# A change to a kernel

A Trainium2 kernel in raw Bass. Each change is traced through the code before it is run; then its result is given, and at the end why.

## The inputs

From the reference program:

~~~python
D_MODEL = 2048
BATCH = 1
SEQ = 256
DEPTH = 1
POOL_WIDTH = D_MODEL // 2
POOL_WINDOWS = (2, 4, 8, 16)
N_POOL_GROUPS = len(POOL_WINDOWS)
POOL_GROUP = POOL_WIDTH // N_POOL_GROUPS
N_Q_HEADS = 16
N_KV_HEADS = 4
GROUP = N_Q_HEADS // N_KV_HEADS
HEAD_DIM = D_MODEL // N_Q_HEADS
NSA_WIDTH = N_Q_HEADS * HEAD_DIM
KV_WIDTH = N_KV_HEADS * HEAD_DIM
CMP_BLOCK = 32
CMP_STRIDE = 16
CMP_HIDDEN = 2 * HEAD_DIM
SEL_BLOCK = 64
N_SEL = 16
WINDOW = 512
Q_BLOCK = 128
ROPE_THETA = 10000.0
EPS = 1e-6
NEG = -1e30
FORCE = 1e6
N_BRANCHES = 2
IN_SPLITS = (POOL_WIDTH, POOL_WIDTH, NSA_WIDTH, KV_WIDTH, KV_WIDTH, KV_WIDTH, KV_WIDTH,
             KV_WIDTH, KV_WIDTH, NSA_WIDTH, 3 * N_Q_HEADS)
D_IN = sum(IN_SPLITS)
HEAD_DIM_2 = 128
N_HEADS_A = D_MODEL // 256
N_KV_A = max(1, N_HEADS_A // 4)
N_HEADS_B = D_MODEL // 256
GRID_W = 64
NA_ROWS = 8
NA_COLS = 16
ROPE_AXIS_DIM = HEAD_DIM_2 // 2
D_FF = -(-(8 * D_MODEL) // (3 * 256)) * 256
NORM_EPS = 1e-6
def setup_inputs(seed=0):
    out = dict(first_inputs(seed))
    for name, value in second_inputs(seed + 1).items():
        if name != "x":
            out[name + "_2"] = value
    return out
def setup_inputs(seed=0):
    import zlib
    import numpy as np
    out = dict(_drawn_inputs(seed))
    spreads = {}
    factors = {'cmp_pe_k': 8.0,
     'cmp_w1_k': 3.286,
     'cmp_w2_k': 3.148,
     'cmp_pe_v': 7.384,
     'b_merge': 8.0,
     'b_ada_2': 3.214,
     'norm1_w_2': 8.0,
     'q_norm_w_2': 8.0,
     'k_norm_w_2': 8.0,
     'nat_rpb_2': 8.0,
     'norm2_w_2': 3.652}
    for name, (base, spread) in spreads.items():
        noise = np.random.default_rng([zlib.crc32(name.encode()), seed]).standard_normal(out[name].shape)
        drawn = base * np.exp(spread * noise) if base else spread * noise
        out[name] = __import__('jax').numpy.asarray(drawn.astype(out[name].dtype))
    for name, factor in factors.items():
        out[name] = (out[name] * factor).astype(out[name].dtype)
    return out
~~~

## The kernel

This version passes the check below. Parts that the changes do not touch are left out, as marked.

~~~python
from contextlib import ExitStack, contextmanager
import numpy as np
import concourse.bass as bass
from concourse import mybir
ALU = mybir.AluOpType
ACT = mybir.ActivationFunctionType
AX = mybir.AxisListType
F32 = mybir.dt.float32
F32R = mybir.dt.float32r
P = 128
S = 256
TB = S // P
D = 2048
KT = D // P
NC = 512
TW = 1024
RING = 4
ADA_RING = 3
N_CONSTS = 9
EPS = 1e-6
# ... lines 21 to 27 left out
NQ, NKV = 16, 4
# ... lines 29 to 32 left out
GRID_W, NA_ROWS, NA_COLS = 64, 8, 16
ROWS = S // GRID_W
D_FF = -(-(8 * D) // (3 * 256)) * 256
FC = D_FF // NC
N_ADA = 6 * D // P
assert S // 64 <= 16 and S <= 512 and ROWS <= NA_ROWS
C_IN = 18
C_IN2 = 9
T_K = D // 256
T_H = T_K // 2
T_Q = T_K // 4
# ... lines 44 to 50 left out
T0, N_TILES = {}, 0
for _name, _n in PHASES:
    T0[_name] = N_TILES
    N_TILES += _n
CHUNKS = [
    ("kcvc", 2), ("ks", 1), ("kw", 1), ("vs", 1), ("cmp_k", 1), ("vw", 1), ("cmp_v", 1), ("gbr", 1),
    ("q01", 2), ("qup", 6), ("nsa", 12), ("merge1", 8),
    ("out1", 4), ("proj2", C_IN2), ("gates2", 8), ("merge2", 8), ("out2", 4),
    ("ff_first", 2), ("ff", 6 * (FC - 1)), ("ff_last", 4),
]
G0, _g = {}, 0
# ... lines 62 to 68 stand in the diff
    _a += _n * _c
    _k += _c
N_KEPT = _k
assert _a == 2 * N_ADA
class At:
    def __init__(self, base, per=0, i=None):
        self.base, self.per, self.i = base, per, i
    def __add__(self, k):
        return At(self.base + k, self.per, self.i)
    @property
    def n(self):
        return self.base if self.i is None else self.per * self.i + self.base
    def slot(self, ring):
        assert self.per % ring == 0
        return self.base % ring
    def lap(self, ring, scale):
        c = (self.base // ring + 1) * scale
        return c if self.i is None else (self.per // ring * scale) * self.i + c
class Count:
    def __init__(self, sem):
        self.sem, self.n, self.local = sem, 0, 0
# ... lines 90 to 101 left out
def build(nc, t):
    ctx = ExitStack()
    with ctx:
        K = 1024
        top = [ctx.enter_context(nc.sbuf_tensor("arena", [P, 212800 // 4], F32))]
        base = nc.sbuf_base - 212800
        base = (base + 31) // 32 * 32
        limit = base + 212700
        def at(name, off, shape, dt=F32):
            size = int(np.prod(shape[1:])) * 4
            assert base + off + size <= limit, (name, off + size)
            return nc.alloc_sbuf_tensor_at(name, shape, dt, offset=base + off)
        def sem(name):
            return ctx.enter_context(nc.semaphore(name))
# ... lines 116 to 121 left out
        def const(name, shape):
            r = at(name, o[0], shape)
            o[0] += (int(np.prod(shape[1:])) * 4 + 31) // 32 * 32
            return r
# ... lines 126 to 136 left out
        n2T_2 = const("n2T_2", [P, KT])
        peT = const("peT", [P, 2, CMP_BLOCK])
        b_adaT = const("b_adaT", [P, N_ADA])
        mod_part = const("mod_part", [P, 18])
# ... lines 141 to 147 stand in the diff
        sums = const("sums", [P, TB, 2, 4])
        inv_rms = const("inv_rms", [P, TB, 2])
        warm = const("warm", [P, 2])
        nmax = const("nmax", [P, 4])
# ... lines 152 to 159 left out
        ADA = 89 * K
        ada = at("ada", ADA, [P, ADA_RING, TW])
        cb = at("cb", ADA + 12 * K, [P, D])
# ... lines 163 to 166 left out
        g12 = at("g12", ADA, [P, 2, 4, NC])
        R = ADA + 20 * K
        SC = R + 72 * K
        proj = at("proj", R, [P, C_IN, TB, NC])
# ... lines 171 to 176 left out
        x1 = at("x1", R + 40 * K, [P, 4, TB, NC])
# ... lines 178 to 182 left out
        xw = at("xw", R + 56 * K, [P, 4, TB, NC])
        ya_hi = at("ya_hi", R, [P, 2, 4, S], F32R)
        yb_hi = at("yb_hi", R + 12 * K, [P, 2, 4, S], F32R)
        ya_lo = at("ya_lo", R + 56 * K, [P, 2, 4, S], F32R)
        yb_lo = at("yb_lo", R + 64 * K, [P, 2, 4, S], F32R)
# ... lines 188 to 193 stand in the diff
        f_act = at("f_act", R + 28 * K, [P, TB, NC])
        final_b = at("final_b", R + 32 * K, [P, 4, NC])
        xn = at("xn", SC, [P, 4, TB, NC])
        squares = at("squares", SC + 16 * K, [P, 2, NC])
        x0 = at("x0", R, [P, 4, TB, NC])
        ckT = at("ckT", SC, [P, 2, NKV, S])
# ... lines 200 to 228 left out
        ps = ctx.enter_context(nc.psum_tensor("ps", [P, 8, NC], F32))
# ... lines 230 to 234 left out
        acc_free = sem("acc_free")
        half_done, half_free = sem("half_done"), sem("half_free")
# ... lines 237 to 246 stand in the diff
        ck_ready, kb_sum, kb_hi_done, kb_ready = sem("ck_ready"), sem("kb_sum"), sem("kb_hi_done"), sem("kb_ready")
        hdn_ready, hdnT_done, hdnT_ready, w2_in = sem("hdn_ready"), sem("hdnT_done"), sem("hdnT_ready"), sem("w2_in")
        cmp_done, kc_roped, kcT_done, cmp_ready = sem("cmp_done"), sem("kc_roped"), sem("kcT_done"), sem("cmp_ready")
# ... lines 250 to 252 left out
        scale_in, x1_in, fin_in = sem("scale_in"), sem("x1_in"), sem("fin_in")
# ... lines 254 to 256 left out
        mod_ready, rows_turned, rows_ready = sem("mod_ready"), sem("rows_turned"), sem("rows_ready")
        rows_out, scale_rows, shift_rows, g_in = sem("rows_out"), sem("scale_rows"), sem("shift_rows"), sem("g_in")
        block_done, x_sum, xw_ready, sq_done = sem("block_done"), sem("x_sum"), sem("xw_ready"), sem("sq_done")
# ... lines 260 to 287 left out
        nsa = Attention("nsa", NKV, 2, 2 + 2 + 2 * 2 + 2 * 3)
        gqa = Attention("gqa", 2, 1, 2 + 4)
        na = Attention("na", 2, 1, 2 + 2 + 4)
        nsa.fill = (8, 1, 3, 4, 3, 2, 3)
        gqa.fill = (6, 2, 3, 3, 2)
        na.fill = (2, 2, 4, 4, 4)
        nsa.chunks, gqa.chunks, na.chunks = 3, 2, 2
# ... lines 295 to 302 left out
        for name, k in (("norm1", 8), ("pool", 4), ("merged1", 8), ("norm2", 8), ("merged2", 8), ("norm3", 8),
                        ("ff", 2 * FC)):
# ... lines 305 to 311 stand in the diff
        CH_NSA = 80
        def score(k, w):
# ... lines 314 to 325 left out
        def _(sp):
            ws = t["ws"]
            x_chunks = t["x"].rearrange("(b p) (c n) -> c p b n", b=TB, c=4)
            for k in range(RING):
                sp.dma_start(x0[:, k], x_chunks[k]).then_inc(x_in[k], 16)
# ... lines 331 to 346 left out
        def _(pool):
# ... lines 348 to 359 left out
            wa = t["wa"]
            def load_ada(k):
                pool.wait_ge(ada_used, (k + (1 - ADA_RING)).n)
                pool.dma_start(ada[:, k.slot(ADA_RING), :], wa[k.n]).then_inc(ada_landed[k.slot(ADA_RING)], 16)
# ... lines 364 to 374 left out
            def rows_store(n, a, b):
                pool.wait_ge(rows_ready, n)
                pool.dma_start(t["rows"][a:b].rearrange("a (k p) -> (a k) p", p=P), rowsT[0:(b - a) * KT, :])\
                    .then_inc(rows_out, 16)
            def row(n):
                return t["rows"][n].rearrange("(c n) -> c n", c=4).partition_broadcast(P)
            n = ADA_TURN["nsa"][0]
            def nsa_loads(i, at_i):
                for k in range(n):
                    load_ada(at_i(ADA0["nsa"] + ADA_RING + k))
                for c in range(2):
                    pool.wait_ge(gate_sum, 2 * i + c + 1)
                    pool.dma_start(bias_c[:], t["b_merge"][2 * i + c + 1].partition_broadcast(P)).then_inc(bias_c_in, 16)
# ... lines 388 to 395 left out
            pool.dma_start(scale_b[:], t["pool_scale"].partition_broadcast(P)).then_inc(scale_in, 16)
# ... lines 397 to 402 left out
            for c in range(4):
                gates_load(0, c, c + 1)
                if c == 0:
                    pool.wait_ge(bias_c_in, 16 * 9)
                    pool.dma_start(trig2[:], t["trig2"]).then_inc(trig2_in, 16)
                    pool.dma_start(qkn[:], t["qkn"].partition_broadcast(P)).then_inc(trig2_in, 16)
                for k in range(n):
                    load_ada(At(ADA0["merge1"] + ADA_RING + n * c + k))
                if c == 0:
                    rows_store(1, 0, 2)
                    pool.wait_ge(tile_used, T0["merge1"] + T_K + T_H)
# ... lines 414 to 416 left out
                if c == 1:
                    pool.wait_ge(rows_out, 16)
                    pool.dma_start(scale1_b[:], row(1)).then_inc(scale_rows, 16)
            pool.wait_ge(tile_used, T0["out1"])
# ... lines 421 to 429 stand in the diff
                    u = TB * g + tb
                    if u:
                        pool.wait_ge(bias_used, u)
                    for half in range(2):
# ... lines 434 to 441 left out
                        pool.wait_ge(gqa.y_done, len(gqa.units) * gqa.groups + 1)
                        gates_load(1, 0, 5)
# ... lines 444 to 460 stand in the diff
            def link(ins):
                chain.on(ins)
                act.wait_ge(act_chain, chain.n)
            def split(k):
                act.wait_ge(raw_landed[k.slot(RING)], k.lap(RING, 16))
                if not (k.i is None and k.base < RING):
                    act.wait_ge(tile_used, (k + (1 - RING)).n)
                act.activation(w_hi[:, k.slot(RING), :], raw[:, k.slot(RING), :], ACT.Copy).then_inc(hi_done, 1)
            def steps(k, n, last=N_TILES):
                for j in range(n):
                    if (k + j).i is not None or (k + j).base + RING < last:
                        split(k + (j + RING))
            def t_copy(r, dst, src=None):
# ... lines 474 to 500 stand in the diff
                act.activation(v, v, ACT.Sqrt).then_inc(std_ready, 1)
            def across(name, kp):
                def round_hi(q):
# ... lines 504 to 506 left out
                    act.activation(a_hi[:, 4 * c:4 * c + 4, tb * P:(tb + 1) * P],
                                   ps[:, 4 + r % 2, :].rearrange("p (k s) -> p k s", k=4), ACT.Copy).then_inc(t_hi, 1)
# ... lines 509 to 530 left out
            def attention(a, i, g, tg, k, gc):
# ... lines 532 to 537 left out
                def from_halves(dst, c, f):
                    s = [rstd[:, tb:tb + 1] if nsa_ else 1.0 for tb in range(TB)]
                    act.wait_ge(half_done, (hc + c + 1).n)
                    act.activation(dst[:, 0], ps[:, 0, :], f, scale=s[0]).then_inc(half_free, 1)
                    act.wait_ge(tile_used, (k + (c + 1) * T_K).n)
                    act.activation(dst[:, 1], ps[:, 1, :], f, scale=s[1]).then_inc(acc_free, 1)
# ... lines 544 to 593 left out
                for j in range(nu + 1):
                    if j < nu:
                        w = a.keys(a.units[j][0])
                        act.wait_ge(a.max_ready, (u0 + j + 1).n)
                        for row in range(4):
                            e = act.activation(prob[:, j % 2, row, 0:w], score(row, w), ACT.Exp,
                                               bias=nms[:, row:row + 1], scale=1.0 if na_ else SCALE,
                                               accum_out=den[:, row:row + 1])
# ... lines 602 to 605 left out
                        act.sem_inc(a.exp_done, 1)
# ... lines 607 to 615 left out
                    if j:
# ... lines 617 to 625 left out
                        else:
                            act.wait_ge(a.pv_done, (u0 + j + 1).n)
                            dst = yb_hi if na_ else ya_hi
                            act.activation(dst[:, i, :, tb * P:(tb + 1) * P],
                                           ps[:, 6, :].rearrange("p (h s) -> p h s", h=4),
                                           ACT.Copy).then_inc(a.y_hi_done, 1)
# ... lines 632 to 635 left out
            for a in (nsa, gqa, na):
                act.sem_inc(a.exp_done, 1)
                act.sem_inc(a.y_hi_done, 1)
                act.sem_inc(a.aux_free, 1)
            act.sem_inc(half_free, 1)
            act.wait_ge(first_in, 32)
            for r in range(8):
                split(At(r))
                act.wait_ge(t_done, TG["norm1"] + r + 1)
                for m in range(2):
# ... lines 646 to 658 stand in the diff
            def evict(c, g, f):
                act.activation(proj[:, c, 0], pair(g)[:, 0], f, scale=rstd[:, 0:1])
                act.activation(proj[:, c, 1], pair(g)[:, 1], f, scale=rstd[:, 1:2]).then_inc(acc_free, 1)
            def project(name, c, n=0):
                steps(At(T0[name] + n * T_K), T_K)
                evict(c, At(G0[name] + n), ACT.Copy)
            def hidden(n):
# ... lines 666 to 668 left out
                act.activation(hdn[:], pair(At(G0[name]))[0:CMP_ROWS, 0, 0:CMP_H], ACT.Silu).then_inc(acc_free, 1)
                act.wait_ge(acc_free, G0[name] + 1 + 2)
                act.sem_inc(hdn_ready, 1)
            def hidden_turned(n):
# ... lines 673 to 683 stand in the diff
            act.activation(kb_hi[:], kbf[:], ACT.Copy).then_inc(kb_hi_done, 1)
            project("vs", 4)
# ... lines 686 to 688 left out
            act.activation(kb_hi[:], kbf[:], ACT.Copy).then_inc(kb_hi_done, 1)
# ... lines 690 to 694 left out
            act.activation(gbT[:], pair(At(G0["gbr"]))[0:3 * NQ, 0, 0:S], ACT.Copy).then_inc(acc_free, 1)
# ... lines 696 to 702 left out
            act.activation(vc[:], ps[0:N_CMP, 5, :], ACT.Copy).then_inc(cmp_ready, 1)
# ... lines 704 to 710 left out
            act.wait_ge(kcT_done, 5)
            act.activation(kcT[:], ps[:, 7, 0:CMP_ROWS], ACT.Copy).then_inc(cmp_ready, 1)
            act.wait_ge(cmp_ready, 2)
            act.sem_inc(gates_out, 16)
# ... lines 715 to 717 left out
            def rows_copy(n, rows):
                act.wait_ge(rows_turned, n)
                if n > 1:
                    act.wait_ge(rows_out, 16 * (n - 1))
                act.activation(rowsT[0:rows, :], ps[0:rows, 7, 0:P], ACT.Copy).then_inc(rows_ready, 1)
# ... lines 723 to 728 left out
            def pool_hi(r):
                act.wait_ge(t_done, TG["pool"] + r + 1)
                act.activation(yp_hi[:, 2 * r:2 * r + 2, :], ps[:, 4 + (TG["pool"] + r) % 2, :], ACT.Copy).then_inc(t_hi, 1)
            k = T0["merge1"]
            steps(At(k), 2)
            for r in range(4):
                act.wait_ge(po_done, r + 1)
                act.activation(poT[:, 2 * r:2 * r + 2, :], ps[:, 4 + r, :], ACT.Copy).then_inc(po_copied, 1)
# ... lines 737 to 768 left out
            with act.Fori(1, C_IN2) as i:
                steps(At(T0["proj2"], T_K, i), T_K)
            for n, a in enumerate((gqa, gqa, na, na)):
                g = n % 2
# ... lines 773 to 779 stand in the diff
                    steps(At(k), 2 * T_H)
                else:
# ... lines 782 to 787 left out
            def act_hi(j, dst):
                for r in range(2):
                    tr = At(TG["ff"] + r + 2 * j.base, 2 * j.per, j.i)
                    act.wait_ge(t_done, (tr + 1).n)
                    act.activation(dst[:, 2 * r:2 * r + 2, :], ps[:, 4 + tr.slot(2), :], ACT.Copy).then_inc(t_hi, 1)
            def gate_silu(g, j):
                act.wait_ge(act_ready, j.n)
                act.wait_ge(acc_free, (g + 2).n)
                act.activation(f_silu[:], pair(g), ACT.Silu).then_inc(acc_free, 1)
            per = 2 * T_K + 4 * T_Q
            def ff_chunk(k, g, j):
                steps(k, 2)
                act_hi(j + -1, f_hi)
                steps(k + 2, T_K - 2)
# ... lines 802 to 811 stand in the diff
            act_hi(At(FC - 1), f2_hi)
            steps(k + (2 * T_K + 2 * T_Q), 2 * T_Q)
            steps(At(T0["ff_last"]), 4 * T_Q)
            act.activation(warm[:], ident[:, 0:2], ACT.Sqrt)
# ... lines 816 to 826 stand in the diff
            chain = Count(dve_chain)
            def link(ins):
                chain.on(ins)
                dve.wait_ge(dve_chain, chain.n)
            def split(k):
                dve.wait_ge(hi_done, (k + 1).n)
                dve.tensor_tensor(w_lo[:, k.slot(RING), :], raw[:, k.slot(RING), :],
                                  w_hi[:, k.slot(RING), :].bitcast(F32), ALU.subtract).then_inc(lo_done, 1)
            def modulation(k, m):
                dve.wait_ge(ada_landed[k.slot(ADA_RING)], k.lap(ADA_RING, 16))
                a = ada[:, k.slot(ADA_RING), :]
                half = k.base % 2
                assert k.per % 2 == 0
                dve.tensor_tensor_reduce(out=a, in0=a, in1=cb[:, half * TW:(half + 1) * TW], scale=1.0, scalar=0.0,
                                         op0=ALU.mult, op1=ALU.add, accum_out=mod_part[:, m:m + 1])\
                    .then_inc(ada_used, 1)
            def keep_modulation(a, n, kept):
                dve.wait_ge(ada_used, (a + n).n)
                dve.tensor_copy(mod2[:, bass.ds(a.n, n)], mod_part[:, 0:n]).then_inc(mod_kept, 1)
                dve.wait_ge(mod_kept, (kept + 1).n)
            def steps(k, n, a=None, na_=0, m0=0):
                done = 0
                for j in range(n):
                    if (k + j).i is not None or (k + j).base + RING < N_TILES:
                        split(k + (j + RING))
                    while done * n < na_ * (j + 1) and done < na_:
                        modulation(a + done, m0 + done)
                        done += 1
# ... lines 855 to 864 left out
            def attention(a, i, g, k, gc, ada0=None, kept=None):
# ... lines 866 to 868 left out
                n_ada = ADA_TURN["nsa"][0]
# ... lines 870 to 926 left out
                for j in range(nu + 1):
                    if j < nu:
# ... lines 929 to 978 left out
                        dve.sem_inc(a.p_ready, 1)
# ... lines 980 to 1000 left out
            for a in (nsa, gqa, na):
                dve.sem_inc(a.y_done, 1)
            dve.sem_inc(gate_used, 1)
# ... lines 1004 to 1006 left out
            for r in range(8):
                split(At(r))
                dve.wait_ge(t_hi, TH["norm1"] + r + 1)
                for m in range(2):
                    k = 2 * r + m
                    lo = dve.scalar_tensor_tensor(out=a_lo[:, k, :], in0=ps[:, 4 + r % 2, m * S:(m + 1) * S],
                                                  scalar=n1T[:, k:k + 1], in1=a_hi[:, k, :].bitcast(F32),
# ... lines 1014 to 1032 stand in the diff
                    keep_modulation(At(ADA0["proj"] + (m - 1) * n_ada // 2), n_ada, At(KEPT0["proj"] + m // 2))
            def block_sum(n, half):
                src = ckT[:, n].rearrange("p h (m l) -> p h m l", l=CMP_STRIDE)[:, :, half:half + N_CMP, :]
                ls = slice(half * CMP_STRIDE, (half + 1) * CMP_STRIDE)
                dst = kbf[:, ls, :].rearrange("p l (h m) -> p h m l", h=NKV)
                for h in range(NKV):
                    chain.on(dve.tensor_tensor(dst[:, h], src[:, h],
                                               peT[:, n, ls].unsqueeze(1).to_broadcast([P, N_CMP, CMP_STRIDE]), ALU.add))
                if half:
                    dve.wait_ge(dve_chain, chain.n)
                    dve.sem_inc(kb_sum, 1)
# ... lines 1044 to 1050 stand in the diff
            block_sum(0, 0)
            project("kw", 3)
# ... lines 1053 to 1074 left out
            dve.sem_inc(kc_roped, 1)
# ... lines 1076 to 1079 left out
            def modulation_sums(k0, k1):
                halves = mod2[:, 2 * k0:2 * k1].rearrange("p (n h) -> p n h", h=2)
                link(dve.tensor_tensor(mod[:, k0:k1], halves[:, :, 0], halves[:, :, 1], ALU.add))
                link(dve.tensor_tensor(mod[:, k0:k1], mod[:, k0:k1], b_adaT[:, k0:k1], ALU.add))
# ... lines 1084 to 1091 left out
            dve.sem_inc(mod_ready, 1)
# ... lines 1093 to 1113 left out
            for c in range(4):
                k, g = T0["merge1"] + c * (T_K + T_H), G0["merge1"] + 2 * c
                a0, m0 = At(ADA0["merge1"] + n * c), n * (c % 2)
# ... lines 1117 to 1220 left out
            def out1_sum(c, tb, g):
                w = slice(0, TB) if tb is None else slice(tb, tb + 1)
                x = x1[:, c, w]
                ins = dve.tensor_tensor(x, pair(g)[:, w], x, ALU.add)
# ... lines 1225 to 1229 left out
                dve.sem_inc(x_sum, 1)
                link(dve.tensor_tensor(xw[:, c, w], x, fin1_b[:, c].unsqueeze(1).to_broadcast([P, w.stop - w.start, NC]),
                                       ALU.mult))
                dve.sem_inc(xw_ready, 1)
# ... lines 1234 to 1257 stand in the diff
            across("norm2", k, g, T0["proj2"], lambda tb: out1_sum(3, tb, g), weigh, residual)
            def copy_out(c, k, g):
                dve.wait_ge(tile_used, (k + T_K).n)
                dve.tensor_copy(proj[:, c], pair(g)).then_inc(acc_free, 1)
# ... lines 1262 to 1266 left out
                    steps(k, T_K, At(ADA0["proj2"] + c * n // 2, n, i), n // 2, c * n // 2)
# ... lines 1268 to 1270 left out
            dve.sem_inc(proj_in, 1)
            dve.wait_ge(trig2_in, 32)
# ... lines 1273 to 1279 stand in the diff
            for c in range(4):
                k, g = T0["merge2"] + c * 2 * T_H, G0["merge2"] + 2 * c
# ... lines 1282 to 1289 left out
                if c:
                    merged_lo("merged2", 2 * c - 1)
# ... lines 1292 to 1298 stand in the diff
                x, scaled = x1[:, c, w], gb[:, w]
                ins = dve.tensor_tensor(scaled, pair(g)[:, w], g12[:, 0, c, :].unsqueeze(1).to_broadcast([P, n, NC]), ALU.mult)
# ... lines 1301 to 1306 left out
                dve.sem_inc(x_sum, 1)
# ... lines 1308 to 1332 left out
            per = 2 * T_K + 4 * T_Q
# ... lines 1334 to 1340 left out
            def gated(k, g):
                dve.wait_ge(acc_free, (g + 3).n)
                dve.wait_ge(tile_used, (k + 2 * T_K).n)
                dve.tensor_tensor(f_act[:], pair(g + 1), f_silu[:], ALU.mult).then_inc(acc_free, 1)
                dve.wait_ge(acc_free, (g + 4).n)
                dve.sem_inc(act_ready, 1)
            def ff_chunk(k, g, j):
                steps(k, 2)
# ... lines 1349 to 1363 stand in the diff
            k, g = At(T0["ff"] + (FC - 2) * per), At(G0["ff"] + (FC - 2) * 6)
            ff_chunk(k, g, At(FC - 1))
            down(k + 2 * T_K, g + 2, 0, 2)
            act_lo(At(FC - 1), f2_hi, f2_lo)
            down(k + 2 * T_K, g + 2, 2, 4)
            dve.wait_ge(fin_in, 32)
# ... lines 1370 to 1372 left out
            def early_sum(c, part):
                if part == 0:
                    link(dve.tensor_tensor(acc[:, c], acc[:, c], g2(c), ALU.mult))
                else:
                    link(dve.tensor_tensor(x1[:, c], x1[:, c], acc[:, c], ALU.add))
            def hand_back(c):
# ... lines 1379 to 1384 stand in the diff
            early_sum(3, 0)
            steps(At(k + 1), 1)
# ... lines 1387 to 1390 left out
            for c in range(2):
# ... lines 1392 to 1394 left out
                dve.sem_inc(x_sum, 1)
            def last_sums(tb):
                for c in range(2, 4):
                    if tb:
                        dve.wait_ge(tile_used, k + (c + 1) * T_Q)
                    else:
                        dve.wait_ge(block_done, BLOCK0["tail"] + c - 1)
                    link(dve.tensor_tensor(acc[:, c, tb], pair(At(g + c))[:, tb], g12[:, 1, c, :], ALU.mult))
                    link(dve.tensor_tensor(x1[:, c, tb], x1[:, c, tb], acc[:, c, tb], ALU.add))
                    dve.sem_inc(x_sum, 1)
            def finish(tb, c):
                dve.scalar_tensor_tensor(out=xn[:, c, tb, :], in0=x1[:, c, tb, :], scalar=inv_rms[:, tb, 0:1],
                                         in1=final_b[:, c], op0=ALU.mult, op1=ALU.mult).then_inc(out_ready, 1)
# ... lines 1408 to 1420 left out
        def _(pe):
# ... lines 1422 to 1449 left out
            def part(x):
# ... lines 1451 to 1453 left out
            def turn(r, blocks, bank=None):
                if bank is None:
                    pe.wait_ge(t_free, (r + 1).n)
                    bank = 4 + r.slot(2)
                for n, b in enumerate(blocks):
                    m = b.shape[-1]
                    ins = pe.transpose(ps[0:m, bank, n * P:n * P + b.shape[0]], b, ident[0:b.shape[0], 0:b.shape[0]])
                return ins
# ... lines 1462 to 1623 left out
            for a in (nsa, gqa, na):
                pe.sem_inc(a.pv_done, 1)
# ... lines 1626 to 1640 left out
            def project(name, n=0):
                gemm(At(T0[name] + n * T_K), At(G0[name] + n), ah, al, T_K)
# ... lines 1643 to 1654 left out
                ins.then_inc(hdnT_done, 1)
            project("kcvc", 1)
# ... lines 1657 to 1667 stand in the diff
            project("vw")
            turn_hidden(0)
# ... lines 1670 to 1703 left out
            ins.then_inc(kcT_done, 1)
# ... lines 1705 to 1708 left out
            def rows_turn(n, k0, k1):
                pe.wait_ge(mod_ready, n)
                pe.transpose(ps[0:k1 - k0, 7, 0:P], mod[:, k0:k1], ident[:, :]).then_inc(rows_turned, 1)
# ... lines 1712 to 1783 left out
            for n, a in enumerate((gqa, gqa, na, na)):
                g = n % 2
                attention(a, g, At(g), At(TG[a.kind] + g * a.tg), At(T0["gates2"] + 2 * T_K * n),
                          At(G0["gates2"] + 2 * n))
# ... lines 1788 to 1794 stand in the diff
                pe.wait_ge(acc_free, (g + 1).n)
                for j in range(T_H):
# ... lines 1797 to 1808 left out
            per = 2 * T_K + 4 * T_Q
# ... lines 1810 to 1815 left out
            def act_in(j):
                pe.wait_ge(t_free, At(TG["ff"] + 2 + 2 * (j.base + 1), 2 * j.per, j.i).n)
            def down(k, g, c0, c1, hi, lo):
                for c in range(c0, c1):
                    gemm(k + c * T_Q, g + c, hi, lo, T_Q)
            def ff_chunk(k, g, j):
                pe.wait_ge(acc_free, (g + 1).n)
                for n in range(2):
                    tile(k + n, pair(g), n, T_K, ah, al)
                turn_act(j + -1)
                for n in range(2, T_K):
                    tile(k + n, pair(g), n, T_K, ah, al)
                gemm(k + T_K, g + 1, ah, al, T_K)
                act_in(j + -1)
            gemm(At(T0["ff_first"] + T_K), At(G0["ff_first"] + 1), ah, al, T_K)
            with pe.Fori(1, FC - 1) as j:
# ... lines 1832 to 1837 stand in the diff
            turn_act(At(FC - 1))
            down(k + 2 * T_K, g + 2, 2, 4, part(f_hi), part(f_lo))
            act_in(At(FC - 1))
# ... lines 1841 to 1857 left out
def constants():
# ... lines 1859 to 1865 left out
    row, col = (pos // GRID_W).astype(f), (pos % GRID_W).astype(f)
# ... lines 1867 to 1883 left out
def layout(v):
    w_in, w_in2 = v["w_in"][0], v["w_in_2"][0]
    at = {"u": 0, "gp": 1024, "q": 2048, "kc": 4096, "vc": 4608, "ks": 5120, "vs": 5632, "kw": 6144, "vw": 6656,
          "gn": 7168}
# ... lines 1888 to 1895 left out
    proj2 = np.concatenate([qk, w_in2[:, 1280:4608]], axis=1)
# ... lines 1897 to 1901 left out
    down = np.stack([tiles(ffd[j * NC:(j + 1) * NC]) for j in range(FC)])
    ff = np.concatenate([gate_up[1:], down[:-1]], axis=1).reshape(-1, P, TW)
    gates = per_chunk(merge[:, :D], merge[:, D:]).reshape(4, 2 * T_K, P, TW)
    nsa = np.concatenate([columns_of("gn", 2048).reshape(4, T_K, P, TW), gates], axis=1).reshape(-1, P, TW)
# ... lines 1906 to 1913 left out
    wa = v["w_ada_2"][0].T.reshape(N_ADA, P, 2, TW).transpose(0, 2, 1, 3).reshape(2 * N_ADA, P, TW)
# ... lines 1915 to 1936 left out
def kernel(**inputs):
# ... lines 1938 to 1942 left out
    t["rows"] = nc.dram_tensor("rows", [6, D], F32).ap()
# ... lines 1944 to 1948 left out
~~~

## The check

Each version is built for the chip and then run in the instruction-level simulator with its race detector on. The run must end, and the outputs must be finite and agree with the reference within bounds. A version can fail by a data race, a semaphore race, a deadlock, NaN or inf, wrong values, a read of memory that it has not written, or a refusal by the build. The simulator fills memory that was never written with NaN and refuses most reads of bytes that still belong to an earlier tile.

## Change 1, to the kernel above

~~~diff
--- before.py
+++ after.py
@@ -62,7 +62,7 @@
 for _name, _n in CHUNKS:
     G0[_name] = _g
     _g += _n
-ADA_TURN = {"proj": (12, 7), "nsa": (6, 4), "merge1": (18, 2), "proj2": (12, 4)}
+ADA_TURN = {"proj": (6, 7), "nsa": (6, 4), "merge1": (18, 2), "out1": (10, 1), "proj2": (12, 4), "ff": (4, 8)}
 ADA0, KEPT0, _a, _k = {}, {}, 0, 0
 for _name, (_n, _c) in ADA_TURN.items():
     ADA0[_name], KEPT0[_name] = _a, _k
@@ -141,7 +141,6 @@
         mod2 = const("mod2", [P, 2 * N_ADA])
         mod = const("mod", [P, N_ADA])
         rowsT = const("rowsT", [4 * KT, P])
-        ssq = const("ssq", [P, TB])
         rstd = const("rstd", [P, TB])
         gates = const("gates", [P, TB, 3 * NQ])
         hss = const("hss", [P, TB, 5])
@@ -188,6 +187,8 @@
         f_hi = at("f_hi", R, [P, 4, S], F32R)
         f_lo = at("f_lo", R + 4 * K, [P, 4, S], F32R)
         acc = at("acc", R + 8 * K, [P, 4, TB, NC])
+        ada2 = at("ada2", R + 56 * K, [P, 2, TW])
+        cb2 = at("cb2", R + 64 * K, [P, D])
         f2_hi = at("f2_hi", R + 56 * K, [P, 4, S], F32R)
         f2_lo = at("f2_lo", R + 60 * K, [P, 4, S], F32R)
         f_silu = at("f_silu", R + 24 * K, [P, TB, NC])
@@ -237,10 +238,12 @@
         t_done, t_free = sem("t_done"), sem("t_free")
         ada_landed = [sem(f"ada_landed{k}") for k in range(ADA_RING)]
         ada_used, mod_kept = sem("ada_used"), sem("mod_kept")
+        ada2_landed, ada2_used = [sem(f"ada2_landed{k}") for k in range(2)], sem("ada2_used")
+        c2_in, c2_ready = sem("c2_in"), sem("c2_ready")
         first_in = sem("first_in")
         x_in = [sem(f"x_in{c}") for c in range(4)]
         consts_in, c_in, c_ready = sem("consts_in"), sem("c_in"), sem("c_ready")
-        norm_sq, norm_var, norm_std, rstd_ready = sem("norm_sq"), sem("norm_var"), sem("norm_std"), sem("rstd_ready")
+        norm_var, norm_std, rstd_ready = sem("norm_var"), sem("norm_std"), sem("rstd_ready")
         t_hi = sem("t_hi")
         proj_in = sem("proj_in")
         dve_chain, act_chain = sem("dve_chain"), sem("act_chain")
@@ -305,7 +308,7 @@
             TH[name] = n
             n += k
         ROUNDS = [(0, 0), (1, 0), (0, 1), (1, 1), (2, 0), (2, 1), (3, 0), (3, 1)]
-        SUM0, SQ0 = {"norm2": 0, "norm3": 5, "tail": 10}, {"norm2": 0, "norm3": 16, "tail": 24}
+        SUM0, SQ0 = {"norm2": 0, "norm3": 5, "tail": 10}, {"norm2": 8, "norm3": 24, "tail": 32}
         BLOCK0, VAR0, XN0 = {"norm2": 0, "norm3": 1, "tail": 2}, {"norm2": 0, "norm3": 2, "tail": 4}, {"norm2": 0, "norm3": 8}
         MERGED = [(c, tb) for c in range(4) for tb in range(TB)]
         CMP_COL = NC - 2 * HD // 8
@@ -421,9 +424,12 @@
             pool.dma_start(fin1_b[:], t["final_norm_w"].partition_broadcast(P)).then_inc(fin_in, 16)
             pool.wait_ge(tile_used, T0["out1"] + T_K)
             pool.dma_start(shift1_b[:], row(0)).then_inc(shift_rows, 16)
-            with pool.Fori((ADA0["proj2"] + ADA_RING) // ADA_RING, 2 * N_ADA // ADA_RING) as i:
+            n = ADA0["ff"] // ADA_RING
+            with pool.Fori((ADA0["out1"] + ADA_RING) // ADA_RING, n) as i:
                 for k in range(ADA_RING):
                     load_ada(At(k, ADA_RING, i))
+            for k in range(n * ADA_RING, ADA0["ff"]):
+                load_ada(At(k))
             pool.wait_ge(mod_ready, 2)
             for g in range(2):
                 for tb in range(TB):
@@ -444,17 +450,26 @@
             pool.wait_ge(gates_out, 16 * 17)
             for c in range(1, 4):
                 gates_load(1, c, 4 + c + 1)
-            rows_store(2, 2, 6)
+            rows_store(2, 2, 5)
             pool.wait_ge(rows_out, 32)
             pool.wait_ge(na.y_done, TB * na.groups + 1)
-            for n, part in enumerate((2, 5)):
-                pool.dma_start(g12[:, n], row(part)).then_inc(g_in, 16)
+            pool.dma_start(g12[:, 0], row(2)).then_inc(g_in, 16)
             pool.wait_ge(tile_used, T0["out2"])
             pool.dma_start(scale2_b[:], row(4)).then_inc(scale_rows, 16)
             pool.wait_ge(tile_used, T0["out2"] + T_K)
             pool.dma_start(shift2_b[:], row(3)).then_inc(shift_rows, 16)
+            pool.dma_start(cb2[:], t["c"].partition_broadcast(P)).then_inc(c2_in, 16)
+            for k in range(2):
+                pool.dma_start(ada2[:, k, :], wa[ADA0["ff"] + k]).then_inc(ada2_landed[k], 16)
             pool.wait_ge(tile_used, T0["ff_first"] + 2 * T_K)
             pool.dma_start(final_b[:], t["final_w"].partition_broadcast(P)).then_inc(fin_in, 16)
+            with pool.Fori(1, KT) as i:
+                for k in range(2):
+                    pool.wait_ge(ada2_used, 2 * i + (k - 1))
+                    pool.dma_start(ada2[:, k, :], wa[2 * i + (ADA0["ff"] + k)]).then_inc(ada2_landed[k], 16)
+            rows_store(3, 5, 6)
+            pool.wait_ge(rows_out, 48)
+            pool.dma_start(g12[:, 1], row(5)).then_inc(g_in, 16)
         @block.scalar
         def _(act):
             chain = Count(act_chain)
@@ -474,27 +489,27 @@
                 act.wait_ge(t_done, (r + 1).n)
                 act.activation(dst, ps[:, 4 + r.slot(2), :] if src is None else src, ACT.Copy).then_inc(t_free, 1)
             squared = [0]
-            def square(c, tb, weighted=False):
+            def square(c, tb, x):
                 n = squared[0]
                 if n >= 2:
                     act.wait_ge(sq_done, n - 1)
                 squared[0] += 1
-                act.activation(squares[:, n % 2], (xw if weighted else x1)[:, c, tb, :], ACT.Square,
-                               accum_out=sums[:, tb, int(weighted), c:c + 1]).then_inc(sq_done, 1)
+                act.activation(squares[:, n % 2], x[:, c, tb, :], ACT.Square,
+                               accum_out=sums[:, tb, int(x is xw), c:c + 1]).then_inc(sq_done, 1)
             def chunk_squares(name, c):
                 act.wait_ge(x_sum, SUM0[name] + c + 1)
                 for tb in range(TB):
-                    square(c, tb)
+                    square(c, tb, x1)
                 if name == "norm2":
                     act.wait_ge(xw_ready, c + 1)
                     for tb in range(TB):
-                        square(c, tb, True)
+                        square(c, tb, xw)
             def last_squares(name, tb):
                 act.wait_ge(x_sum, SUM0[name] + 3 + tb + 1)
-                square(3, tb)
+                square(3, tb, x1)
                 if name == "norm2":
                     act.wait_ge(xw_ready, 3 + tb + 1)
-                    square(3, tb, True)
+                    square(3, tb, xw)
             def std(name, tb):
                 act.wait_ge(var_ready, VAR0[name] + tb + 1)
                 v = inv_rms[:, tb, 0:2 if name == "norm2" else 1]
@@ -646,13 +661,11 @@
                     k = 2 * r + m
                     hi = act.activation(a_hi[:, k, :], ps[:, 4 + r % 2, m * S:(m + 1) * S], ACT.Copy, scale=n1T[:, k:k + 1])
                 hi.then_inc(t_hi, 1)
-            for tb in range(TB):
-                act.activation(xn[:, :, tb, :], x0[:, :, tb, :], ACT.Square, accum_out=ssq[:, tb:tb + 1]).then_inc(norm_sq, 1)
-                split(At(8 + tb))
+                square(r // 2, r % 2, x0)
+            split(At(8))
+            split(At(9))
             act.wait_ge(norm_var, 1)
-            act.activation(rstd[:, :], ssq[:, :], ACT.Sqrt).then_inc(norm_std, 1)
-            act.wait_ge(c_in, 16)
-            act.activation(cb[:], cb[:], ACT.Silu).then_inc(c_ready, 1)
+            act.activation(rstd[:, :], rstd[:, :], ACT.Sqrt).then_inc(norm_std, 1)
             split(At(10))
             split(At(11))
             act.wait_ge(rstd_ready, 1)
@@ -673,11 +686,15 @@
                 act.wait_ge(hdnT_done, n + 1)
                 act.activation(hdnT[:, n, :, :], ps[:, 4, 0:2 * CMP_ROWS], ACT.Copy).then_inc(hdnT_ready, 1)
             evict(0, At(G0["kcvc"]), ACT.Copy)
-            project("kcvc", 1, 1)
+            steps(At(T0["kcvc"] + T_K), 2)
+            act.wait_ge(c_in, 16)
+            act.activation(cb[:], cb[:], ACT.Silu).then_inc(c_ready, 1)
+            steps(At(T0["kcvc"] + T_K + 2), T_K - 2)
+            evict(1, At(G0["kcvc"] + 1), ACT.Copy)
             project("ks", 2)
             for r in range(4):
                 act.wait_ge(kcT_done, r + 1)
-                act.activation(ckT[:, r // 2, 2 * (r % 2):2 * (r % 2) + 2, :], ps[:, 4 + r % 2, :], ACT.Copy)\
+                act.activation(ckT[:, r // 2, 2 * (r % 2):2 * (r % 2) + 2, :], ps[:, 4 + r, :], ACT.Copy)\
                     .then_inc(ck_ready, 1)
             project("kw", 3)
             act.wait_ge(kb_sum, 1)
@@ -773,7 +790,7 @@
                 attention(a, g, At(g), At(TG[a.kind] + g * a.tg), At(T0["gates2"] + 2 * T_K * n),
                           At(G0["gates2"] + 2 * n))
                 if n == 1:
-                    rows_copy(2, 4 * KT)
+                    rows_copy(2, 3 * KT)
             for c in range(4):
                 k = T0["merge2"] + c * 2 * T_H
                 if c == 0:
@@ -802,10 +819,13 @@
                 gate_silu(g, j)
                 steps(k + T_K, T_K)
             gate_silu(At(G0["ff_first"]), At(0))
+            act.wait_ge(c2_in, 16)
+            act.activation(cb2[:], cb2[:], ACT.Silu).then_inc(c2_ready, 1)
             steps(At(T0["ff_first"] + T_K), T_K)
             with act.Fori(1, FC - 1) as j:
                 ff_chunk(At(T0["ff"] - per, per, j), At(G0["ff"] - 6, 6, j), At(0, 1, j))
                 steps(At(T0["ff"] - per + 2 * T_K, per, j), 4 * T_Q)
+            rows_copy(3, KT)
             k = At(T0["ff"] + (FC - 2) * per)
             ff_chunk(k, At(G0["ff"] + (FC - 2) * 6), At(FC - 1))
             steps(k + 2 * T_K, 2 * T_Q)
@@ -816,11 +836,11 @@
             for c in range(2):
                 act.wait_ge(x_sum, SUM0["tail"] + c + 1)
                 for tb in range(TB):
-                    square(c, tb)
+                    square(c, tb, x1)
             for tb in range(TB):
                 for c in range(2, 4):
                     act.wait_ge(x_sum, SUM0["tail"] + 2 * tb + c + 1)
-                    square(c, tb)
+                    square(c, tb, x1)
                 std("tail", tb)
         @block.vector
         def _(dve):
@@ -1014,19 +1034,16 @@
                                                   op0=ALU.mult, op1=ALU.subtract)
                 lo.then_inc(t_free, 1)
             split(At(8))
-            dve.wait_ge(norm_sq, 2)
-            dve.tensor_scalar(ssq[:, :], ssq[:, :], 1.0 / D, EPS, ALU.mult, ALU.add).then_inc(norm_var, 1)
+            dve.wait_ge(sq_done, 8)
+            link(dve.tensor_reduce(rstd[:], sums[:, :, 0, :], AX.X, ALU.add))
+            dve.tensor_scalar(rstd[:, :], rstd[:, :], 1.0 / D, EPS, ALU.mult, ALU.add).then_inc(norm_var, 1)
             split(At(9))
             dve.wait_ge(norm_std, 1)
             link(dve.reciprocal(rstd[:, :], rstd[:, :]))
             dve.sem_inc(rstd_ready, 1)
-            dve.wait_ge(consts_in, 16 * N_CONSTS)
-            dve.wait_ge(c_ready, 1)
+            split(At(10))
+            split(At(11))
             n_ada = ADA_TURN["proj"][0]
-            for n in range(2):
-                split(At(10 + n))
-                modulation(At(ADA0["proj"] + n), n)
-            modulation(At(ADA0["proj"] + 2), 2)
             def project(name, m, n=0):
                 steps(At(T0[name] + n * T_K), T_K, At(ADA0["proj"] + m * n_ada // 2), n_ada // 2, (m % 2) * n_ada // 2)
                 if m % 2:
@@ -1044,7 +1061,10 @@
             def block_lo(n):
                 dve.wait_ge(kb_hi_done, n + 1)
                 dve.tensor_tensor(kb_lo[:], kbf[:], kb_hi[:].bitcast(F32), ALU.subtract).then_inc(kb_ready, 1)
-            steps(At(T0["kcvc"] + T_K), T_K, At(ADA0["proj"] + 3), n_ada - 3, 3)
+            steps(At(T0["kcvc"] + T_K), 2)
+            dve.wait_ge(consts_in, 16 * N_CONSTS)
+            dve.wait_ge(c_ready, 1)
+            steps(At(T0["kcvc"] + T_K + 2), T_K - 2, At(ADA0["proj"]), n_ada)
             keep_modulation(At(ADA0["proj"]), n_ada, At(KEPT0["proj"]))
             project("ks", 2)
             dve.wait_ge(ck_ready, 4)
@@ -1234,24 +1254,33 @@
             for c in range(4):
                 k = T0["out1"] + c * T_K
                 g = At(G0["out1"] + c)
+                n = ADA_TURN["out1"][0] // 2
+                a0, m0 = At(ADA0["out1"] + n * (c - 1)), n * (c - 1)
                 if c == 0:
                     steps(At(k), 3)
                     merged_lo("merged1", 6)
                     steps(At(k + 3), 1)
                     merged_lo("merged1", 7)
+                elif c < 3:
+                    steps(At(k), RING, a0, 2, m0)
                 else:
                     steps(At(k), RING)
+                if c:
                     if c == 1:
                         dve.wait_ge(scale_rows, 16)
                     if c == 3:
                         dve.wait_ge(shift_rows, 16)
                     weigh(c - 1)
                 if c < 3:
-                    steps(At(k + RING), T_K - RING)
+                    if c == 0:
+                        steps(At(k + RING), T_K - RING)
+                        dve.wait_ge(fin_in, 16)
+                    else:
+                        steps(At(k + RING), T_K - RING, a0 + 2, n - 2, m0 + 2)
                     dve.wait_ge(tile_used, k + T_K)
-                    if c == 0:
-                        dve.wait_ge(fin_in, 16)
                     out1_sum(c, None, g)
+                if c == 2:
+                    keep_modulation(At(ADA0["out1"]), 2 * n, At(KEPT0["out1"]))
             def residual(n):
                 if n < TB:
                     dve.tensor_scalar(x1[:, :, n, :], xw[:, :, n, :], inv_rms[:, n, 0:1], None, ALU.mult)
@@ -1273,7 +1302,7 @@
             for n, a in enumerate((gqa, gqa, na, na)):
                 attention(a, n % 2, At(n % 2), At(T0["gates2"] + 2 * T_K * n), At(G0["gates2"] + 2 * n))
                 if n == 0:
-                    modulation_sums(2 * KT, N_ADA)
+                    modulation_sums(2 * KT, 5 * KT)
                     part = mod[:, 4 * KT:5 * KT]
                     link(dve.scalar_tensor_tensor(out=part, in0=part, scalar=1.0, in1=n2T_2[:], op0=ALU.add, op1=ALU.mult))
                     dve.sem_inc(mod_ready, 1)
@@ -1292,7 +1321,7 @@
                 steps(At(k + T_H + 1), T_H - 1)
                 gate_part(1, c, k, 2 * T_H, g + 1, gb)
                 merged_sum(c, g)
-            dve.wait_ge(g_in, 32)
+            dve.wait_ge(g_in, 16)
             def out2_sum(c, tb, g):
                 w = slice(0, TB) if tb is None else slice(tb, tb + 1)
                 n = w.stop - w.start
@@ -1349,15 +1378,36 @@
                 act_lo(j + -1, f_hi, f_lo)
                 steps(k + 2, 2 * T_K - 2)
                 gated(k, g)
-            def down(k, g, c0, c1):
+            def modulation2(k, m):
+                dve.wait_ge(ada2_landed[k.slot(2)], k.lap(2, 16))
+                a, half = ada2[:, k.slot(2), :], k.base % 2
+                dve.tensor_tensor_reduce(out=a, in0=a, in1=cb2[:, half * TW:(half + 1) * TW], scale=1.0, scalar=0.0,
+                                         op0=ALU.mult, op1=ALU.add, accum_out=mod_part[:, m:m + 1])\
+                    .then_inc(ada2_used, 1)
+            def down(k, g, c0, c1, a=None):
                 for c in range(c0, c1):
                     steps(k + c * T_Q, T_Q)
+                    if a is not None:
+                        modulation2(a + c, c)
                     dve.wait_ge(tile_used, (k + (c + 1) * T_Q).n)
                     dve.tensor_tensor(acc[:, c], pair(g + c), acc[:, c], ALU.add).then_inc(acc_free, 1)
             k = At(T0["ff_first"])
             steps(k + T_K, T_K)
             gated(k, At(G0["ff_first"]))
-            with dve.Fori(1, FC - 1) as j:
+            dve.wait_ge(c2_ready, 1)
+            n, turns_ff = ADA_TURN["ff"]
+            assert turns_ff + 1 < FC - 1
+            with dve.Fori(1, turns_ff + 1) as j:
+                k, g = At(T0["ff"] - per, per, j), At(G0["ff"] - 6, 6, j)
+                ff_chunk(k, g, At(0, 1, j))
+                a = At(-n, n, j)
+                down(k + 2 * T_K, g + 2, 0, 4, a)
+                dve.wait_ge(ada2_used, (a + n).n)
+                dve.tensor_copy(mod2[:, bass.ds((a + ADA0["ff"]).n, n)], mod_part[:, 0:n]).then_inc(mod_kept, 1)
+                dve.wait_ge(mod_kept, At(KEPT0["ff"], 1, j).n)
+            modulation_sums(5 * KT, N_ADA)
+            dve.sem_inc(mod_ready, 1)
+            with dve.Fori(turns_ff + 1, FC - 1) as j:
                 k, g = At(T0["ff"] - per, per, j), At(G0["ff"] - 6, 6, j)
                 ff_chunk(k, g, At(0, 1, j))
                 down(k + 2 * T_K, g + 2, 0, 4)
@@ -1379,6 +1429,7 @@
                 dve.wait_ge(tile_used, k + (c + 1) * T_Q)
                 dve.tensor_tensor(acc[:, c], pair(At(g + c)), acc[:, c], ALU.add).then_inc(acc_free, 1)
             dve.wait_ge(acc_free, g + 2)
+            dve.wait_ge(g_in, 32)
             early_sum(2, 0)
             early_sum(2, 1)
             steps(At(k), 1)
@@ -1657,11 +1708,9 @@
             project("ks")
             pe.wait_ge(acc_free, G0["kcvc"] + 2 + 2)
             for r in range(4):
-                if r >= 2:
-                    pe.wait_ge(ck_ready, r - 1)
                 blocks = [proj[:, r // 2, tb, (2 * (r % 2) + k) * HD:(2 * (r % 2) + k + 1) * HD]
                           for k in range(2) for tb in range(TB)]
-                turn(None, blocks, bank=4 + r % 2).then_inc(kcT_done, 1)
+                turn(None, blocks, bank=4 + r).then_inc(kcT_done, 1)
             project("kw")
             project("vs")
             hidden(0)
@@ -1788,7 +1837,7 @@
                 if g:
                     pe.wait_ge(a.y_done, len(a.units) * a.groups + 1)
                 if n == 1:
-                    rows_turn(2, 2 * KT, 6 * KT)
+                    rows_turn(2, 2 * KT, 5 * KT)
             pe.wait_ge(acc_free, G0["merge2"] + 2)
             for c in range(4):
                 k, g = At(T0["merge2"] + c * 2 * T_H), At(G0["merge2"] + 2 * c)
@@ -1832,6 +1881,7 @@
                 k, g = At(T0["ff"] - per, per, j), At(G0["ff"] - 6, 6, j)
                 ff_chunk(k, g, At(0, 1, j))
                 down(k + 2 * T_K, g + 2, 0, 4, part(f_hi), part(f_lo))
+            rows_turn(3, 5 * KT, 6 * KT)
             k, g = At(T0["ff"] + (FC - 2) * per), At(G0["ff"] + (FC - 2) * 6)
             ff_chunk(k, g, At(FC - 1))
             down(k + 2 * T_K, g + 2, 0, 2, part(f_hi), part(f_lo))
~~~

### Trace

1. Hunks in order.
- `ADA_TURN`: turns re-split, with new keys "out1" and "ff".
- `ssq` dropped. `ada2` (R+56K, 8K) and `cb2` (R+64K, 8K) added. Semaphores `ada2_landed`, `ada2_used`, `c2_in`, `c2_ready` added, `norm_sq` dropped.
- `SQ0` shifted by 8.
- Pool: new loop bounds, rows 2..4 stored as store 2, `g12[:, 0]` only, `cb2`/`ada2` loads, a loop for 30 more tiles, then row 5 stored and `g12[:, 1]` loaded.
- ACT: `square` takes its source, norm1 squares move into the round loop, Silu of `cb` moves later, `ckT` copies come from banks 4..7, `rows_copy(2, 3 * KT)`, Silu of `cb2`, `rows_copy(3, KT)`.
- DVE: `rstd` from `sums`, later first modulations, modulations in out1, `modulation2` in ff, split ff loop, `g_in` 16 then 32.
- PE: banks 4..7 for the four kc/vc turns, `rows_turn(2, .., 5*KT)` and `rows_turn(3, ..)`.

2. Totals. N_ADA = 96, so 192 are needed: 42+24+36+10+48+32 = 192. ADA0 is proj 0, nsa 42, merge1 66, out1 102, proj2 112, ff 160. KEPT0 is 0, 7, 11, 13, 14, 18. Row r needs tiles 32r..32r+31. Rows 0 and 1 need tiles below 64 and nsa ends at 66. Rows 2..4 end at 160 = ADA0["ff"]. The division is exact.

3. Does Pool load each tile once? nsa gives 45..68 and merge1 gives 69..104. The out1 loop runs from 105//3 = 35 to 53, giving 105..158, and the tail loads 159. Nothing is skipped. Tile 159 waits for `ada_used` 157, met in proj2, before Pool reaches `mod_ready` 2. The loads for 3..44 are in left-out lines.

4. Slots with the new bases. proj2 has base 112, per 12: slot 1, lap (37+1)*16 + 64i, and (112+12i)//3 = 37+4i. It agrees. Parity follows the base because per is even.

5. Norm1 squares. Round r ends with `square(r // 2, r % 2, x0)`. Round r transposes columns 256r..256r+255, which lie in chunk r//2, and ACT has passed `t_done`, so PE had seen that chunk land. `x_in[c]` covers both token blocks. n = 0..7 alternates the two `squares` slots with `sq_done` n-1 waits. `sums[:, tb, 0, c]` gets all 8 cells.
DVE waits `sq_done` 8, reduces [P,2,4] to [P,2], and the `link` wait stands before the scale; the Trainium skill (VectorE page) says a same-engine read-after-write needs such a wait. ACT's Sqrt waits `norm_var`. `evict(0)` overwrites x0[:, 0], but ACT passed `norm_var`, which follows `sq_done` 8. Whether another tensor sits at SC+16K this early is in left-out lines.

6. Square counts: 8 for norm1, 16 for norm2 (8..24), 8 for norm3 (24..32), then tail from 32. `SQ0` = 8, 24, 32 fits.

7. The Silu of `cb`. ACT does splits 12 and 13, waits `c_in`, runs Silu and increments `c_ready`. DVE does the same two splits and then waits `c_ready`, so there is no cycle. Splits 0..11 cover kcvc block 0. Then 6 modulations run over 6 steps with columns 0..5, kept as number 1. `project("ks", 2)` takes tiles 6..8, and "kw" takes 9..11 with columns 3..5. The keep starts at (3-1)*3 = 6 with n 6. Fine.

8. Banks 4..7 for the kc/vc turns. With no `ck_ready` wait left, does any turn overwrite an unread one? Each bank is written once, and ACT reads `4 + r` after `kcT_done` r+1, so PE writes a different bank than ACT reads. The next printed reuse is bank 4 through `turn_hidden(0)`, fed by `hdn_ready`, which ACT raises after its four copies. Banks 5 and 7 are rewritten later still. Norm1 never used 6 or 7.

9. out1 modulations. n = 5. c=1 uses a0 = 102, m0 = 0: two in the first four steps (done at j=0 and j=2), then 104..106 in the other four. c=2 takes 107..111 with columns 5..9. `keep_modulation(102, 10, 13)` waits `ada_used` 112 and `mod_kept` 14. Tile 104's load needs `ada_used` 102, the end of merge1. Tile 105's load sits behind `tile_used` T0["out1"] + T_K, which PE reaches with chunk 0. DVE has already supplied those splits, so nothing locks. `fin_in` 16 is waited in chunk 0 before `out1_sum` uses `fin1_b`; Pool issued that load at `tile_used` T0["out1"].
`mod_part` is 18 wide and its earlier contents were kept under a wait.

10. ff indices. D_FF = 22*256 = 5632, FC = 11. The DVE loops cover j = 1..8 and j = 9, matching 1..9 on ACT and PE. a = At(-4, 4, j). For j=1, c=0: slot 0, lap (-2+1)*16+32 = 16. For c=3: slot 1, lap (-1//2+1)*16+32 = 32. For j=8, c=3 the index is 31: lap 0+256 = 256, i.e. 16 loads of slot 1. Pool gives 2 + 15 rounds of 2 = 32 tiles, so slot 1 has 16. The last destination is (156+32) = 188..191. `ada2_used` waits 4j, `mod_kept` 18+j. All correct.

11. Ring hazards on `ada2`. Pool loads tile 2i+k after `ada2_used` 2i+k-1, and that increment rides on the in-place reduce of the slot's previous tile. Only one DMA per slot semaphore is in flight. `mod_part[0:4]` is reused only after the `mod_kept` wait.

12. Space under `ada2`/`cb2`: R+56K..72K. Listed neighbours include `xw`, used in out1/norm2; `ya_lo`, `yb_lo`, operands of merge2, finished at `tile_used` T0["out2"]+T_K; `f2_hi`, `f2_lo`, written after the loop. `f2_hi` is written by ACT after `t_done` of the last chunk, which follows `act_ready` from DVE's `ff_chunk(k, g, At(FC - 1))`, after all `ada2_used`. x1 ends at R+56K and acc at R+24K. The positions of `scale2_b`, `shift2_b` and `gb` are left out, so an overlap cannot be tested here.

13. `cb2`: Pool loads with `c2_in`, ACT waits 16, applies Silu in place and raises `c2_ready`; DVE waits 1 before its loop. Pool's next wait, ff_first+2*T_K, does not depend on `ada2_used`. No cycle.

14. Row 5 path. DVE sums mod[80:96] under links, then `mod_ready` 3. PE transposes into bank 7 after its loop; ff uses the pairs and banks 4/5, so bank 7 is idle. ACT's `rows_copy(3, KT)` waits `rows_turned` 3 and `rows_out` 32 before overwriting `rowsT`. Pool stores [5:6], waits 48, and loads `g12[:, 1]`. A DMA reading what a DMA wrote has the completion wait demanded by the skill's DMA page. `early_sum(2, 0)`, the first printed use of `g2`, comes after `g_in` 32. `out2_sum` reads only `g12[:, 0]` and waits 16, which just one DMA can have raised.

15. Row 2..4 path: 48 columns turned, 48 rows copied, [2:5] stored from rowsT[0:48]. Scale row 4 is weighted at mod[64:80], inside the summed range.

16. Weighing. No fault was found in the printed lines. The riskiest new access is the `ada2`/`cb2` load into R+56K..72K during out2, closed against printed tensors by `pool.wait_ge(tile_used, T0["out2"] + T_K)`; next is `squares` in norm1. Left-out placements keep some risk. The forecast is a pass.

Verdict before the run: it passes the check (chance of passing: 77 in 100).

### Result

The version passed the check. It also gave the right result on a Trainium2 chip.

## Why change 1 passed

A near version read memory that it had not written, or went out of bounds:

~~~text
RuntimeError: Attempt to read data for sbuf tensor xn_121 (id: 79) accessed memory that's potentially conflicting with
  - ya_151 (line 113, 
~~~

From that version to this one:

~~~diff
--- before.py
+++ after.py
@@ -1266,4 +1266,5 @@
                 else:
                     steps(At(k), RING)
+                if c:
                     if c == 1:
                         dve.wait_ge(scale_rows, 16)
~~~

The body of `weigh` is left out; from its place before norm2 and from the tensor that the message names, `weigh(c - 1)` in the vector engine's out1 loop is taken to write `xn` chunks 0 to 2. The change inserts a branch `elif c < 3: steps(At(k), RING, a0, 2, m0)` before the old `else`. It keeps the result right with a separate `if c:` around the `scale_rows` wait, the `shift_rows` wait and `weigh(c - 1)`.

In the near version that line is absent, so the block belongs to the final `else`, which only c = 3 reaches. `weigh(0)` and `weigh(1)` are never issued, and the c == 1 wait on `scale_rows` goes with them. Only `weigh(2)` of those three runs. Chunks 0 and 1 of `xn` therefore keep an earlier tensor's bytes, and the message reports a read through `xn_121` of memory that conflicts with `ya_151`. Likely this is the norm2 read of chunk 0 or 1, since the message does not name the instruction.

With `if c:`, c = 1, 2 and 3 weigh chunks 0, 1 and 2, as the passing kernel's two-way `if c == 0 ... else` did. The deciding rule, that for most reads the bytes must last have been written under the tensor's name, comes from the check's text and the message. The same missing writes would give norm2 stale input on a chip; not run.

The trace in hindsight. Step 9 covers the deciding hunk but checks only the modulations and their keep, the tile loads, `fin_in` and `mod_part`; it never asks whether `weigh(c - 1)` still runs for c = 1, 2 and 3, so the real risk is left unclosed. Step 16 instead ranks `ada2`/`cb2` and `squares` as riskiest.

Steps 5 and 12 leave open what lies at SC+16K early and where `scale2_b`, `shift2_b` and `gb` sit; both rest on left-out lines. The pass shows that no conflict there stops the check, without showing the placements. The counts of 192 tiles, `ada_used` 112 and lap 256 hold on recount.

To carry over. When a branch is inserted ahead of an `else` that also held shared work, list for each loop index which producer calls and waits still run, and compare that with every chunk the consumer reads.
